# A change to a kernel

A Trainium2 kernel in raw Bass. Each change is traced through the code before it is run; then its result is given, and at the end why.

## The inputs

From the reference program:

~~~python
D_MODEL = 1024
BATCH = 1
SEQ = 512
DEPTH = 2
DEC_BATCH = 8
DEC_SEQ = 8
PAST_LEN = 2048
PAGE_SIZE = 128
N_EVEN = (DEPTH + 1) // 2
N_ODD = DEPTH // 2
EPS = 1e-6
CHUNK = 128
A_W = D_MODEL // 2
A_G = 4
A_C = A_W // A_G
B_W = D_MODEL // 2
HB = 8
NB = B_W // HB
W_LORA = 64
A_LORA = 64
G_LORA = 128
P_B = 3 * B_W + W_LORA + A_LORA + G_LORA
GN_EPS = 64e-5
C_W = D_MODEL // 2
NBLK = 8
BW = C_W // NBLK
CONV_W = 4
LRU_C = 8.0
H_D = 8
HD = 64
N_KV = 2
H_I = 8
D_I = 32
TOPK_MAX = 256
Q_BLOCK = 128
P_D = H_D * HD + 2 * N_KV * HD + H_I * D_I + D_I + H_I
ROPE_THETA = 500000.0
P_EVEN = 2 * A_W + P_B
P_ODD = 2 * C_W + P_D
MEM = 256
XH = 4
XHD = D_MODEL // XH
D_FF = ((8 * D_MODEL // 3 + 255) // 256) * 256
kernel_name = 'hybrid_gmlp_rwkv7_rglru_dsa_decode_step'
~~~

The reference program's inputs, by name, type and shape:

~~~text
x_prompt: float32 [1, 512, 1024]
x_sample: float32 [8, 8, 1024]
mem_prompt: float32 [1, 256, 1024]
state_rwkv: float32 [1, 8, 8, 64, 64]
state_rwkv_shift: float32 [1, 8, 1792]
state_lru_h: float32 [1, 8, 512]
state_lru_conv: float32 [1, 8, 3, 512]
cache_attn_k: float32 [1, 160, 128, 2, 64]
cache_attn_v: float32 [1, 160, 128, 2, 64]
cache_attn_kidx: float32 [1, 160, 128, 32]
cache_mem_k: float32 [2, 8, 256, 4, 256]
cache_mem_v: float32 [2, 8, 256, 4, 256]
page_table: int32 [8, 16]
norm_mix: float32 [2, 1024]
norm_x: float32 [2, 1024]
norm_mem: float32 [2, 1024]
norm_ffn: float32 [2, 1024]
norm_final: float32 [1024]
w_xq: float32 [2, 1024, 1024]
w_xk: float32 [2, 1024, 1024]
w_xv: float32 [2, 1024, 1024]
w_xo: float32 [2, 1024, 1024]
w_ff_gate: float32 [2, 1024, 2816]
w_ff_up: float32 [2, 1024, 2816]
w_ff_down: float32 [2, 2816, 1024]
e_w_in: float32 [1, 1024, 2816]
e_w_out: float32 [1, 1024, 1024]
a_ln_g: float32 [1, 512]
a_ln_b: float32 [1, 512]
a_ws: float32 [1, 4, 128, 128]
a_bs: float32 [1, 4, 128]
b_mu: float32 [1, 1792]
b_w0: float32 [1, 512]
b_wB: float32 [1, 64, 512]
b_a0: float32 [1, 512]
b_aB: float32 [1, 64, 512]
b_gB: float32 [1, 128, 512]
b_kk: float32 [1, 512]
b_ka: float32 [1, 512]
b_rk: float32 [1, 8, 64]
b_gn_g: float32 [1, 512]
b_gn_b: float32 [1, 512]
o_w_in: float32 [1, 1024, 2088]
o_w_out: float32 [1, 1024, 1024]
c_conv_w: float32 [1, 4, 512]
c_conv_b: float32 [1, 512]
c_wx: float32 [1, 8, 64, 64]
c_bx: float32 [1, 512]
c_wa: float32 [1, 8, 64, 64]
c_ba: float32 [1, 512]
c_lambda: float32 [1, 512]
~~~

## The kernel

This version passes the check below. Parts that the changes do not touch are left out, as marked.

~~~python
from contextlib import ExitStack
import numpy as np
import concourse.bass as bass
from concourse import mybir
ALU = mybir.AluOpType
ACT = mybir.ActivationFunctionType
F32 = mybir.dt.float32
I32 = mybir.dt.int32
F32R = mybir.dt.float32r
AX_X = mybir.AxisListType.X
ds = bass.ds
P = 128
D = 1024
KT = D // P
TP, NS, LS = 512, 8, 8
TS = NS * LS
T = TP + TS
HT = T // 2
# ... lines 19 to 21 left out
MEM = 256
XH, XHD = 4, 256
DFF = 2816
FT = DFF // P
# ... lines 26 to 32 left out
SLOTS = 4
SLOT = 1408
# ... lines 35 to 39 left out
EW_T, OW_T = 22, 17
CREDIT = 1
# ... lines 42 to 122 left out
NCONST = _n
class Chain:
    def __init__(self, eng, sem):
        self.eng, self.sem, self.n, self.k = eng, sem, 0, 0
    def __call__(self, ins):
# ... lines 128 to 130 left out
        self.eng.wait_ge(self.sem, self.n)
# ... lines 132 to 137 left out
class Gemm:
    blocks = 0
    outs = 0
    def __init__(self, src, n_out, kt, per_out=1):
        self.src, self.n_out, self.kt, self.per_out = src, n_out, kt, per_out
        self.g0, self.o0 = Gemm.blocks, Gemm.outs
# ... lines 144 to 147 left out
    def steps(self):
        at, left = 0, self.n
        if self.g0 == 0:
            yield 0, SLOTS, 1
            at, left = SLOTS, left - SLOTS
# ... lines 153 to 157 left out
def build(nc, a, out):
# ... lines 159 to 161 left out
    def S(name):
        if name not in sems:
            sems[name] = ctx.enter_context(nc.semaphore(name))
        return sems[name]
    with ctx:
        def sb(name, width):
            return ctx.enter_context(nc.sbuf_tensor(name, [P, width], F32))
        X = sb("X", KT * T)[:, :].rearrange("p (k t) -> p k t", k=KT)
        H = sb("H", KT * T)[:, :].rearrange("p (k t) -> p k t", k=KT)
        PJt = sb("PJ", EW_T * T)
        PJ = PJt[:, :].rearrange("p (k t) -> p k t", k=EW_T)
        PMt = sb("PM", 14 * T)
        PM = PMt[:, :].rearrange("p (k t) -> p k t", k=14)
        ring = sb("ring", SLOTS * SLOT)[:, :].rearrange("p (s n) -> p s n", s=SLOTS)
        cst = sb("cst", NCONST)
# ... lines 177 to 180 left out
        with nc.sbuf_tensor("SC", [P, 13720], F32) as SC:
            pass
        SPt = ctx.enter_context(nc.sbuf_tensor("split", [P, 2 * KT * T + 4 * D], F32R))
        HH = SPt[:, 0:KT * T].rearrange("p (k t) -> p k t", k=KT)
        HL = SPt[:, KT * T:2 * KT * T].rearrange("p (k t) -> p k t", k=KT)
        WH, WL = (SPt[:, 2 * KT * T + 2 * D * x:2 * KT * T + 2 * D * (x + 1)].rearrange("p (s n) -> p s n", s=2) for x in range(2))
        ps = ctx.enter_context(nc.psum_tensor("ps", [P, 8, 512], F32))
# ... lines 188 to 190 left out
        def G(name, k=0):
            o, _ = PCOL[name]
            return par[:, o + k:o + k + 1]
        def two(ap):
            return ap.rearrange("p (a b) -> p a b", a=2)
        def pair(b):
            return ps[:, b:b + 2, 0:HT]
        G_EIN = Gemm("w_ein", EW_T, KT)
        G_EOUT = Gemm("w_eout", KT, KT)
        layers = []
        G_MIX = [G_EIN, G_EOUT]
        plan = [G_EIN, G_EOUT]
        for l in range(2):
            if l == 1:
                G_OIN, G_OOUT = Gemm("w_oin", OW_T, KT), Gemm("w_oout", KT, KT)
                plan += [G_OIN, G_OOUT]
            g = dict(k=Gemm(f"w_xk{l}", KT, KT), v=Gemm(f"w_xv{l}", KT, KT), q=Gemm(f"w_xq{l}", KT, KT),
# ... lines 208 to 213 stand in the diff
            for at, k, reps in g.steps():
                def body(it):
                    for j in range(k):
                        b = g.g0 + at + j
                        if b >= SLOTS or reps > 1:
                            sp.wait_ge(S("block_done"), it * SLOTS + (b - SLOTS + 1))
                        sp.dma_start(ring[:, b % SLOTS, 0:w], src[it * SLOTS + (at + j)]).then_inc(S(f"slot{b % SLOTS}"), 16)
                if reps == 1:
                    body(0)
                else:
                    with sp.Fori(0, reps) as it:
                        body(it)
        def product(pe, g, rhs, norm=None):
            for at, k, reps in g.steps():
                def body(it):
                    for j in range(k):
                        b = g.g0 + at + j
                        o = g.o0 + (at + j) // g.per_out
                        sub = (at + j) % g.per_out
                        outs = SLOTS // g.per_out
                        pe.wait_ge(S(f"slot{b % SLOTS}"), it * 16 + 16 * (b // SLOTS + 1))
                        if sub == 0 and (o >= 2 or reps > 1):
                            pe.wait_ge(S("out_taken"), it * outs + (o - 1))
                        for kt in range(g.kt):
                            if norm is not None and at == 0 and j == 0:
                                pe.wait_ge(S("normed"), KT * norm + kt + 1)
                            for h in range(2):
                                mm = nc.tensor.matmul(ps[:, 2 * (o % 2) + h, 0:HT], ring[:, b % SLOTS, kt * P:(kt + 1) * P],
                                                      rhs[:, sub * g.kt + kt, h * HT:(h + 1) * HT],
                                                      start=(sub == 0 and kt == 0),
                                                      stop=(sub == g.per_out - 1 and kt == g.kt - 1))
                        mm.then_inc(S("block_done"), 1)
                if reps == 1:
                    body(0)
                else:
                    with pe.Fori(0, reps) as it:
                        body(it)
        def take(dve, g, dst, add):
            for at, k, reps in g.steps():
                def body(it):
                    for j in range(k):
                        if (at + j) % g.per_out != g.per_out - 1:
                            continue
                        b = g.g0 + at + j
                        o = (at + j) // g.per_out
                        bank = 2 * ((g.o0 + o) % 2)
                        dve.wait_ge(S("block_done"), it * SLOTS + (b + 1))
                        d = dst[:, ds(it * (SLOTS // g.per_out) + o, 1), :].rearrange("p o (a b) -> p (o a) b", a=2)
                        if add:
                            nc.vector.tensor_tensor(d, pair(bank), d, ALU.add).then_inc(S("out_taken"), 1)
                        else:
                            nc.vector.tensor_copy(d, pair(bank)).then_inc(S("out_taken"), 1)
                if reps == 1:
                    body(0)
# ... lines 268 to 273 stand in the diff
        def norm_act(act, n, x_ready):
            x_ready(act)
            for k in range(0, KT, 2):
                nc.scalar.activation(SQ[:, k, :], X[:, k, :], ACT.Square).then_inc(S("square_even"), 1)
            act.wait_ge(S("norm_sum"), n + 1)
            nc.scalar.activation(two(RMS), pair(4), ACT.Sqrt, bias=eps[:, 0:1], scale=1.0 / D).then_inc(S("norm_root"), 1)
        def norm_pe(pe, n):
            for k in range(KT):
                pe.wait_ge(S("square_odd" if k % 2 else "square_even"), 4 * n + k // 2 + 1)
                for h in range(2):
# ... lines 284 to 298 stand in the diff
        A_U = PJ[:, 0:4, :]
        A_SQ = PM[:, 0:4, :]
        A_MU = PM[:, 4, :]
        A_VT = PMt[:, 5 * T:5 * T + 5 * 512].rearrange("p (c n) -> p c n", c=5)
        WS = SC[:, 0:512].rearrange("p (g t) -> p g t", g=4)
        WSS = SC[0:TS, 512:768].rearrange("p (g t) -> p g t", g=4)
        BS = SC[0:1, 768:1280]
        BSS = SC[0:1, 1280:1536]
        def bc(ap, n):
            return ap.unsqueeze(1).broadcast_to([ap.shape[0], n, ap.shape[1]])
        def a_act(act):
            taken(G_EIN)(act)
# ... lines 311 to 313 left out
            nc.scalar.activation(two(A_MU), pair(6), ACT.Sqrt, bias=eps[:, 0:1], scale=1.0 / AW).then_inc(S("a_root"), 1)
        def column_sums(pe, src, bank, lhsT, n=4):
# ... lines 316 to 341 left out
        def a_dve(dve, link):
# ... lines 343 to 363 left out
            nc.vector.tensor_tensor(H[:, 0:4, 0:TP], A_U[:, :, 0:TP], ps[:, 0:4, :], ALU.mult).then_inc(S("a_out"), 1)
            nc.vector.tensor_tensor(H[:, 0:4, TP:T], A_U[:, :, TP:T],
                                    ps[:, 4, 0:4 * TS].rearrange("p (g t) -> p g t", g=4), ALU.mult).then_inc(S("a_out"), 1)
# ... lines 367 to 376 left out
        at = [0]
# ... lines 378 to 396 left out
        def b_pre_dve(dve, link):
# ... lines 398 to 407 left out
            nc.vector.tensor_tensor(seqs(d)[:, :, :, 0], SH0, seqs(s)[:, :, :, 0], ALU.subtract).then_inc(S("b_shift"), 1)
# ... lines 409 to 413 left out
            nc.vector.tensor_copy(SHO[:, :, 1:9], seqs(PB[:, :, TP:T])[:, :, :, LS - 1]).then_inc(S("b_shift"), 1)
# ... lines 415 to 419 left out
            for k in range(4):
                nc.vector.tensor_tensor_scan(LC[:, k, :], RESET, KD[:, k, :], 0.0, ALU.mult, ALU.add).then_inc(S("b_scan"), 1)
# ... lines 422 to 424 left out
            for k in range(4):
                nc.vector.tensor_scalar(KI[:, k, :], K[:, k, :], G("k_k", k), None, ALU.mult).then_inc(S("b_kk"), 1)
# ... lines 427 to 436 left out
            nc.vector.tensor_tensor(KD, LC, KD, ALU.subtract).then_inc(S("b_before"), 1)
# ... lines 438 to 445 left out
        def b_pre_act(act):
# ... lines 447 to 452 left out
            for k in range(4):
                nc.scalar.activation(two(KD[:, k, :]), pair(2 * k), ACT.Sigmoid, bias=G("w0", k)).then_inc(S("b_sig"), 1)
            act.wait_ge(S("b_products"), 2)
            for k in range(4):
                nc.scalar.activation(two(BI[:, k, :]), pair(2 * k), ACT.Sigmoid, bias=G("a0", k)).then_inc(S("b_sig"), 1)
# ... lines 458 to 465 left out
        def b_pre_pe(pe):
# ... lines 467 to 472 left out
            pe.wait_ge(S("a_out"), 2)
# ... lines 474 to 492 left out
        def spread(dst, src, mask=None):
# ... lines 494 to 497 left out
        def mm4(bank, lhsT, rhs, start=True, stop=True):
# ... lines 499 to 566 left out
        def chunk_act(act, n, levels, sample):
            act.wait_ge(S("c_turned"), n + 1)
            nc.scalar.activation(TM.rearrange("p x q n -> p x (q n)"), ps[:, 0:4, :], ACT.Copy).then_inc(S("c_tm"), 1)
            for l in range(1, levels):
                for s, qs in enumerate(STREAMS):
                    act.wait_ge(S("c_ymm"), 2 * (5 * n + l) + (s - 1))
                    nc.scalar.activation(Yb[:, qs], stream(3 * s, s), ACT.Copy).then_inc(S("c_y"), 1)
            act.wait_ge(S("c_w1mm"), n + 1)
            nc.scalar.activation(W1, banks(6), ACT.Copy).then_inc(S("c_w1"), 1)
# ... lines 576 to 578 left out
            nc.scalar.activation(KD[:, :, ds(n * 64, 64)], ps[:, 5, 0:256].rearrange("p (q t) -> p q t", q=4),
                                 ACT.Copy).then_inc(S("c_yout"), 1)
# ... lines 581 to 585 left out
        def spread_x(x, n, k):
            spread(XB[:, x], (KD, BI, KI, V)[x][:, :, ds(n * 64 + 64 * k, 64)]).then_inc(S("c_spread"), 1)
        def chunk_rest(n, k):
            nc.vector.tensor_copy(RDc, RD[:, :, ds(n * 64 + 64 * k, 64)]).then_inc(S("c_spread"), 1)
            nc.vector.tensor_copy(PC, LC[:, :, ds(n * 64 + (64 * k + 63), 1)].rearrange("p q o -> p (q o)"))\
              .then_inc(S("c_spread"), 1)
        def chunk_dve(dve, n, levels, sample, link):
# ... lines 593 to 597 left out
            nc.vector.tensor_tensor(MTb, bc(C("ident"), 4), MTb, ALU.subtract).then_inc(S("c_mt0"), 1)
# ... lines 599 to 604 left out
            for l in range(1, levels):
                if not sample and 2 <= l < 6:
                    spread_x(l - 2, n, 1)
                for s, qs in enumerate(STREAMS):
                    dve.wait_ge(S("c_mm"), 2 * (5 * n + l) + (s - 1))
                    nc.vector.tensor_tensor(MTb[:, qs], MTb[:, qs], stream(3 * s + 1, s), ALU.subtract).then_inc(S("c_inverse"), 1)
                    nc.vector.tensor_tensor(Mb[:, qs], Mb[:, qs], stream(3 * s + 2, s), ALU.subtract).then_inc(S("c_inverse"), 1)
# ... lines 612 to 646 left out
        def sample_state_dve(dve, link):
            dve.wait_ge(S("c_w1"), NRC + 1)
            with dve.Fori(0, NS) as b:
# ... lines 650 to 653 left out
                spread(Sbb, S0[:, ds(b, 1), :, :].rearrange("p o q n -> p (o q) n")).then_inc(S("s_operands"), 1)
# ... lines 655 to 674 left out
        def b_post_dve(dve, link):
# ... lines 676 to 689 left out
            link(nc.vector.tensor_tensor(RD, RD, KD, ALU.add))
            nc.vector.tensor_tensor(RD, RD, GT, ALU.mult).then_inc(S("b_out"), 1)
# ... lines 692 to 694 left out
            head_sums(KD).then_inc(S("b_products"), 1)
            pe.wait_ge(S("b_ysq"), 1)
            head_sums(RD).then_inc(S("b_products"), 1)
            pe.wait_ge(S("b_root"), 2)
            pe.wait_ge(S("b_bonus"), 4)
            head_sums(LC).then_inc(S("b_products"), 1)
        def b_post_act(act):
# ... lines 702 to 710 stand in the diff
        XQ = PJ[:, 0:8, :]
        SKt, SVt = PJt[:, 8 * T:8 * T + 4096], PMt[:, 0:4096]
        SKs = [SKt[:, 2048 * i:2048 * (i + 1)].rearrange("p (k m) -> p k m", k=KT) for i in range(2)]
        SVs = [SVt[:, 2048 * i:2048 * (i + 1)].rearrange("p (j n) -> p j n", j=2) for i in range(2)]
        XP = PMt[:, 4096:5120].rearrange("p (i m) -> p i m", i=4)
        XPT = PMt[:, 5120:6144].rearrange("p (j q) -> p j q", j=2)
        XQS = PMt[:, 6144:7168].rearrange("p (d q) -> p d q", d=2)
        XVS = PMt[:, 7168:7680].rearrange("p (j n) -> p j n", j=2)
        XST = PMt[:, 7680:7700]
        YQZ = [SC[:, 10752 + 256 * i:10752 + 256 * (i + 1)].rearrange("p (k c) -> p k c", k=KT) for i in range(2)]
        YP = [SC[0:32, 11264 + 256 * i:11264 + 256 * (i + 1)] for i in range(2)]
        YPT = [SC[:, 11776 + 64 * i:11776 + 64 * (i + 1)].rearrange("p (j c) -> p j c", j=2) for i in range(2)]
        YST = SC[0:32, 11904:11912]
        XSC = XHD ** -0.5
        def mem_act(act, l):
            act.wait_ge(S("mem_in"), 16 * (l + 1))
            nc.scalar.activation(MSQ, MR, ACT.Square).then_inc(S("m_square"), 1)
            act.wait_ge(S("m_sum"), l + 1)
            nc.scalar.activation(RM, ps[:, 6, 0:MEM], ACT.Sqrt, bias=eps[:, 0:1], scale=1.0 / D).then_inc(S("m_root"), 1)
# ... lines 730 to 740 left out
        def memory_product(pe, g, keys):
            for at, k, reps in g.steps():
                def body(it):
                    for j in range(k):
                        b = g.g0 + at + j
                        o = g.o0 + at + j
                        pe.wait_ge(S(f"slot{b % SLOTS}"), it * 16 + 16 * (b // SLOTS + 1))
                        pe.wait_ge(S("out_taken"), it * SLOTS + (o - 1))
                        bank = ps[:, 2 * (o % 2), 0:MEM]
                        for half in range(1 if keys else 2):
                            for kt in range(KT):
                                w = ring[:, b % SLOTS, kt * P:(kt + 1) * P]
                                if keys:
                                    mm = nc.tensor.matmul(bank, w, MN[:, kt, :], start=(kt == 0), stop=(kt == KT - 1))
                                else:
                                    mm = nc.tensor.matmul(bank[:, half * P:(half + 1) * P], MN[:, kt, half * P:(half + 1) * P],
                                                          w, start=(kt == 0), stop=(kt == KT - 1))
                        mm.then_inc(S("block_done"), 1)
# ... lines 759 to 761 left out
        def memory_take(dve, g, keys):
            for at, k, reps in g.steps():
                with dve.Fori(0, reps) as it:
                    for j in range(k):
                        b = g.g0 + at + j
                        dve.wait_ge(S("block_done"), it * SLOTS + (b + 1))
                        bank = ps[:, 2 * ((g.o0 + at + j) % 2), 0:MEM]
                        if keys:
                            d = MK[:, ds(it * SLOTS + (at + j), 1), :].rearrange("p o m -> p (o m)")
                            nc.vector.tensor_copy(d, bank).then_inc(S("out_taken"), 1)
                        else:
# ... lines 773 to 778 stand in the diff
            pool.wait_ge(S("out_taken"), layers[l]["q"].o1)
            with pool.Fori(0, XH) as h:
                n = h + 4 * l
                pool.wait_ge(S("x_logits"), n + CREDIT)
                nc.gpsimd.tensor_copy(XQS, XQ[:, ds(h * 2, 2), 0:TP]).then_inc(S("x_q"), 1)
                for i in range(2):
                    pool.wait_ge(S("y_logits"), h * 2 + max(8 * l + i - 1, 0) + CREDIT)
                    for hh in range(XH):
                        q = XQ[:, 2 * hh:2 * hh + 2, ds(h * (2 * LS) + (TP + i * LS), LS)]
                        nc.gpsimd.tensor_copy(YQZ[i][:, 2 * hh:2 * hh + 2, LS * hh:LS * hh + LS], q).then_inc(S("y_q"), 1)
                pool.wait_ge(S("x_outmm"), n + CREDIT)
                nc.gpsimd.tensor_copy(XVS, MV[:, :, ds(h * XHD, XHD)]).then_inc(S("x_v"), 1)
        def cross_pe(pe, l):
# ... lines 792 to 801 left out
            def y_logits(h, i):
# ... lines 803 to 806 left out
                pe.wait_ge(S("y_out"), h * 2 + 8 * l + CREDIT)
# ... lines 808 to 811 left out
            def turn(h, last):
# ... lines 813 to 824 left out
                pe.wait_ge(S("x_out"), n * 2 + CREDIT)
# ... lines 826 to 847 left out
            pe.wait_ge(S("out_taken"), layers[l]["q"].o1)
# ... lines 849 to 852 left out
        def cross_dve(dve, l, link):
# ... lines 854 to 864 left out
            def turn(h, last):
# ... lines 866 to 885 left out
                for i in range(2):
# ... lines 887 to 889 left out
                    nc.vector.tensor_copy(H[:, :, ds(h * (2 * LS) + (TP + i * LS), LS)], o).then_inc(S("y_out"), 1)
# ... lines 891 to 896 left out
        def cross_act(act, l):
# ... lines 898 to 910 left out
            def turn(h, last):
                y_exp(h, 0)
                if not last:
# ... lines 914 to 916 left out
                for d in range(2):
                    nc.scalar.activation(H[:, ds(h * 2 + d, 1), 0:TP].rearrange("p o t -> p (o t)"), ps[:, 4 + d, :], ACT.Copy)\
                      .then_inc(S("x_out"), 1)
            x_exp(0, 0)
            with act.Fori(0, XH - 1) as h:
                turn(h, False)
# ... lines 923 to 1009 stand in the diff
        CA = SC[:, 0:4 * T].rearrange("p (k t) -> p k t", k=4)
        WXA = SC[:, 2304:3328].rearrange("p (x k n) -> p x k n", x=2, k=4)
        LH0 = SC[:, 3328:3360].rearrange("p (k b) -> p k b", k=4)
        LCV = SC[:, 3360:3456].rearrange("p (k b j) -> p k b j", k=4, b=NS)
        LS8, LU, LR, LP = (SC[:, 3456 + 4 * i:3460 + 4 * i] for i in range(4))
        CO = SC[:, 3480:3480 + 4 * 27].rearrange("p (k n) -> p k n", k=4)
        HO = SC[:, 3600:3636].rearrange("p (k n) -> p k n", k=4)
        def c_dve(dve, link):
            taken(G_OIN)(dve)
# ... lines 1019 to 1023 left out
            for k in range(4):
# ... lines 1025 to 1028 left out
                for j in (2, 1, 0):
                    d = 3 - j
                    for o, i in ((XC[:, k, d:TP], XI[:, k, 0:TP - d]), (xs[:, :, d:LS], xi[:, :, 0:LS - d]),
                                 (xs[:, :, 0:d], LCV[:, k, :, j:3])):
                        nc.vector.scalar_tensor_tensor(o, i, w(j), o, ALU.mult, ALU.add).then_inc(S("l_tap"), 1)
# ... lines 1034 to 1068 left out
            nc.vector.tensor_copy(HO[:, :, 1:9], seqs(XC[:, :, TP:T])[:, :, :, LS - 1]).then_inc(S("l_h_out"), 1)
            dve.wait_ge(S("l_decay"), 10)
            nc.vector.tensor_tensor(H[:, 0:4, :], XC, GP, ALU.mult).then_inc(S("l_out"), 1)
        def c_act(act):
# ... lines 1073 to 1075 left out
            for x, (dst, bias) in enumerate(((GX, "bx"), (GA, "ba"))):
                act.wait_ge(S("l_gates"), x + 1)
                for k in range(4):
                    nc.scalar.activation(two(dst[:, k, :]), pair(2 * k), ACT.Sigmoid, bias=G(bias, k)).then_inc(S("l_sig"), 1)
# ... lines 1080 to 1102 left out
        at[0] = 0
# ... lines 1104 to 1156 left out
        def d_rope_dve(dve, link):
# ... lines 1158 to 1162 left out
            nc.vector.tensor_tensor(Q1, Q1, RT, ALU.add).then_inc(S("d_roped"), 1)
# ... lines 1164 to 1172 left out
            nc.vector.tensor_tensor(two(KR), pair(6), two(ROT[:, 2, :]), ALU.mult).then_inc(S("d_roped"), 1)
# ... lines 1174 to 1273 left out
        def d_prompt_dve(dve, link):
# ... lines 1275 to 1281 left out
            with dve.Fori(0, 4) as g:
                link.enter(g, 4 * 2)
                for i in range(4):
# ... lines 1285 to 1299 left out
                    dst = H[:, ds(g + 4, 1), i * P:w].rearrange("p o t -> p (o t)")
                    nc.vector.tensor_copy(dst, ps[:, 4, 0:P]).then_inc(S("p_out"), 1)
# ... lines 1302 to 1315 left out
        def pages_in(sp):
# ... lines 1317 to 1326 left out
            def kv(b, i, again):
# ... lines 1328 to 1335 left out
                for g, pg in enumerate(numbers):
                    sp.dma_start(VS[i][:, g, :], a["pool_v"][ds(pg, 1)].rearrange("o n d -> (o n) d")).then_inc(S(f"pv{i}"), 16)
# ... lines 1338 to 1350 left out
        def d_index_pool(pool):
            nc.gpsimd.memset(WSs, 0.0).then_inc(S("zeroed"), 1)
            pool.wait_ge(S("zeroed"), 3)
            with pool.Fori(0, NS) as b:
# ... lines 1355 to 1357 left out
                nc.gpsimd.tensor_copy(KNb, KR[0:32, ds(b * LS + TP, LS)]).then_inc(S("t_copy"), 1)
                nc.gpsimd.tensor_copy(WSs[:, 0:TS], WSB[:, ds(b, 1), :].rearrange("p o t -> p (o t)")).then_inc(S("t_copy"), 1)
        def d_index_pe(pe):
            pe.wait_ge(S("i_relu"), len(blocks))
            def add(b, i, c, first):
# ... lines 1363 to 1404 left out
        def d_index_dve(dve, link):
            dve.wait_ge(S("t_sum"), 5 * NS + CREDIT)
            nc.vector.tensor_copy(SS[:, 0:PAST].rearrange("p (c n) -> p c n", c=4), ps[0:TS, 2:6, :]).then_inc(S("d_ready"), 1)
            nc.vector.tensor_tensor(SS[:, PAST:LK], ps[0:TS, 6, 0:LS], C("causal_n")[0:TS], ALU.add).then_inc(S("d_ready"), 1)
            dve.wait_ge(S("d_ready"), 8)
        def d_sample_pool(pool):
            nc.gpsimd.memset(QB, 0.0).then_inc(S("zeroed"), 1)
            pool.wait_ge(S("zeroed"), 4)
            with pool.Fori(0, NS) as b:
                pool.wait_ge(S("u_logits"), b + CREDIT)
                for v in range(2):
                    r = slice(64 * v, 64 * v + 64)
                    nc.gpsimd.tensor_copy(QB[r, 32 * v:32 * v + 32].rearrange("p (g t) -> p g t", g=4),
                                          Q1[r, :, ds(b * LS + TP, LS)]).then_inc(S("u_copy"), 1)
                nc.gpsimd.tensor_copy(MRb, C("mask_rows")[0:TS, ds(b * 64, 64)]).then_inc(S("u_copy"), 1)
                pool.wait_ge(S("u_outmm"), b + CREDIT)
                nc.gpsimd.tensor_copy(VNb, VN[:, ds(b, 1), :].rearrange("p o d -> p (o d)")).then_inc(S("u_copy"), 1)
        def d_sample_pe(pe):
# ... lines 1423 to 1432 left out
            def outputs(b, i):
# ... lines 1434 to 1442 left out
                pe.wait_ge(S("u_out"), b * 2 + 2 * i + CREDIT)
# ... lines 1444 to 1457 left out
        def d_sample_dve(dve, link):
# ... lines 1459 to 1466 left out
            def rest(b, last):
# ... lines 1468 to 1477 left out
                for v in range(2):
                    r = slice(64 * v, 64 * v + 64)
                    nc.vector.tensor_copy(H[r, 4:8, ds(b * LS + TP, LS)],
                                          ps[r, 7, 64 + 32 * v:96 + 32 * v].rearrange("p (g t) -> p g t", g=4)).then_inc(S("u_out"), 1)
# ... lines 1482 to 1495 left out
        LD = layers
        RES = [lambda e: e.wait_ge(S("x_in"), 16), taken(G_EOUT), taken(LD[0]["o"]), taken(LD[0]["d"]), taken(G_OOUT),
               taken(LD[1]["o"]), taken(LD[1]["d"])]
        GAINS = ["mix0", "x0", "ffn0", "mix1", "x1", "ffn1", "final"]
        block = ctx.enter_context(nc.Block())
        def normed(eng, n):
            eng.wait_ge(S("normed"), KT * (n + 1))
        @block.sync
        def _(sp):
            sp.dma_start(X, a["x"]).then_inc(S("x_in"), 16)
# ... lines 1506 to 1521 left out
            for l in range(2):
                if l == 1:
                    weights_in(sp, G_OIN)
                    pages_in(sp)
                    weights_in(sp, G_OOUT)
                for k in ("k", "v", "q"):
                    weights_in(sp, LD[l][k])
                cache_in(l)
                for k in ("o", "gu", "d"):
                    weights_in(sp, LD[l][k])
        @block.gpsimd
        def _(pool):
            nc.gpsimd.memset(ones[:, :], 1.0).then_inc(S("consts_set"), 1)
            for name in CREDITED:
# ... lines 1536 to 1543 stand in the diff
                pool.dma_start(dst, a[name]).then_inc(S("b_in"), 16)
            pool.dma_start(PT[:, :], a["table"]).then_inc(S("b_in"), 16)
            pool.wait_ge(S("cst_in"), 16)
            pool.wait_ge(S("a_normed"), 1)
            pool.dma_start(out["cv"], A_V[:, :, TP:T]).then_inc(S("cv_stored"), 16)
            with pool.Fori(0, NRC) as n:
                chunk_pool(pool, n, LEVELS, False)
            chunk_pool(pool, NRC, 3, True)
            pool.wait_ge(S("b_shift"), LS + 2)
            pool.dma_start(out["sh"], SHO).then_inc(S("b_stored"), 16)
            pool.wait_ge(S("s_state"), NS)
            pool.dma_start(out["rs"], S0).then_inc(S("b_stored"), 16)
            for hh in range(2):
                r = slice(64 * hh, 64 * hh + 64)
# ... lines 1558 to 1563 stand in the diff
                pool.dma_start(out["mv"][l], MV).then_inc(S("m_stored"), 16)
# ... lines 1565 to 1574 stand in the diff
                pool.dma_start(out["v"], V1).then_inc(S("d_stored"), 16)
                pool.wait_ge(S("l_h_out"), 2)
                pool.dma_start(out["h"], HO).then_inc(S("c_stored"), 16)
                pool.wait_ge(S("d_ready"), 6)
                pool.dma_start(out["k"], K1).then_inc(S("d_stored"), 16)
                pool.dma_start(out["ki"], KR[0:32]).then_inc(S("d_stored"), 16)
                d_index_pool(pool)
                d_prompt_pool(pool)
                d_sample_pool(pool)
                pool.wait_ge(S("c_stored"), 32)
                pool.wait_ge(S("d_stored"), 48)
                pool.wait_ge(S("u_out"), 2 * NS + CREDIT)
            normed(pool, 6)
            pool.dma_start(out["y"], H).then_inc(S("y_stored"), 16)
            pool.wait_ge(S("y_stored"), 16)
# ... lines 1590 to 1621 stand in the diff
                memory_product(pe, LD[l]["k"], True)
# ... lines 1623 to 1667 stand in the diff
            b_pre_dve(dve, link)
            for x in range(4):
                spread_x(x, 0, 0)
            chunk_rest(0, 0)
            with dve.Fori(0, NRC) as n:
                link.enter(n, 1 + 2)
                chunk_dve(dve, n, LEVELS, False, link)
            link.leave(NRC)
# ... lines 1676 to 1702 stand in the diff
    v = np.asarray(v)
    return np.ascontiguousarray(v.reshape(v.shape[0] // P, P, *v.shape[1:]).swapaxes(0, 1))
def blocks_of(w, kt):
    k, n = w.shape
    b = w.reshape(k // (kt * P), kt, P, n // P, P).transpose(3, 0, 2, 1, 4)
    return np.ascontiguousarray(b).reshape(-1, P, kt * P)
B_COLS = np.concatenate([np.arange(0, 512), np.arange(576, 1600), np.arange(512, 576), np.arange(1600, 1792)])
HEADS = np.concatenate([np.r_[64 * j:64 * j + 64, 64 * (4 + j):64 * (4 + j) + 64] for j in range(4)])
def kernel(**i):
# ... lines 1712 to 1754 left out
    s0 = i["state_rwkv"][0].reshape(NS, 4, 2, 64, 64)
# ... lines 1756 to 1809 left out
~~~

## The check

Each version is built for the chip and then run in the instruction-level simulator with its race detector on. The run must end, and the outputs must be finite and agree with the reference within bounds. A version can fail by a data race, a semaphore race, a deadlock, NaN or inf, wrong values, a read of memory that it has not written, or a refusal by the build. The simulator fills memory that was never written with NaN and refuses most reads of bytes that still belong to an earlier tile.

## Change 1, to the kernel above

~~~diff
--- before.py
+++ after.py
@@ -208,6 +208,11 @@
                      o=Gemm(f"w_xo{l}", KT, KT), gu=Gemm(f"w_gu{l}", 2 * FT, KT), d=Gemm(f"w_d{l}", KT, FT // 2, 2))
             layers.append(g)
             plan += list(g.values())
+        split_in_order = [G_EIN, G_EOUT, layers[0]["o"], layers[0]["gu"], G_OIN, G_OOUT, layers[1]["o"], layers[1]["gu"]]
+        blocks_split = 0
+        for n, g in enumerate(split_in_order):
+            g.s0, g.h0 = blocks_split, KT * n
+            blocks_split += g.n
         def weights_in(sp, g):
             src = a[g.src]
             w = g.kt * P
@@ -268,6 +273,84 @@
                 else:
                     with dve.Fori(0, reps) as it:
                         body(it)
+        def rounds(eng, g, body):
+            at = 0
+            if g.g0 == 0:
+                for c in range(4):
+                    body(0, c)
+                at = 4
+            reps = (g.n - 2 - at) // 4
+            with eng.Fori(0, reps) as it:
+                for c in range(at, at + 4):
+                    body(it, c)
+            for c in range(at + 4 * reps, g.n):
+                body(0, c)
+        def split_product(pe, g, free=None):
+            def body(it, c):
+                o = g.o0 + c
+                pe.wait_ge(S("w_low"), it * 4 + (g.s0 + c + 1))
+                if free:
+                    free(it, c)
+                elif o >= 2:
+                    pe.wait_ge(S("out_taken"), it * 4 + (o - 1))
+                for kt in range(KT):
+                    if c == 0:
+                        pe.wait_ge(S("h_low"), g.h0 + kt + 1)
+                    w = slice(kt * P, (kt + 1) * P)
+                    for n, (lhsT, rhs) in enumerate(((WL, HH), (WH, HL), (WH, HH))):
+                        for h in range(2):
+                            mm = nc.tensor.matmul(ps[:, 2 * (o % 2) + h, 0:HT], lhsT[:, c % 2, w], rhs[:, kt, h * HT:(h + 1) * HT],
+                                                  start=(kt == 0 and n == 0), stop=(kt == KT - 1 and n == 2))
+                mm.then_inc(S("block_done"), 1)
+            rounds(pe, g, body)
+        def high(act, g, it, c):
+            b = g.g0 + c
+            act.wait_ge(S(f"slot{b % SLOTS}"), it * 16 + 16 * (b // SLOTS + 1))
+            if b >= 2:
+                act.wait_ge(S("block_done"), it * 4 + (b - 1))
+            nc.scalar.activation(WH[:, c % 2, :], ring[:, b % SLOTS, 0:D], ACT.Copy).then_inc(S("w_high"), 1)
+        def low(dve, g, it, c):
+            dve.wait_ge(S("w_high"), it * 4 + (g.s0 + c + 1))
+            nc.vector.tensor_tensor(WL[:, c % 2, :], ring[:, (g.g0 + c) % SLOTS, 0:D], WH[:, c % 2, :], ALU.subtract)\
+              .then_inc(S("w_low"), 1)
+        def split_high(act, g, ready=None, step=None):
+            for c in range(2):
+                high(act, g, 0, c)
+            for k in range(KT):
+                if ready:
+                    ready(k)
+                nc.scalar.activation(HH[:, k, :], H[:, k, :], ACT.Copy).then_inc(S("h_high"), 1)
+            def body(it, c):
+                act.wait_ge(S("block_done"), it * 4 + (g.g0 + c + 1))
+                if step:
+                    step(it, c)
+                if not (isinstance(it, int) and c + 2 >= g.n):
+                    high(act, g, it, c + 2)
+            rounds(act, g, body)
+        def low_tile(dve, g, k):
+            dve.wait_ge(S("h_high"), g.h0 + k + 1)
+            nc.vector.tensor_tensor(HL[:, k, :], H[:, k, :], HH[:, k, :], ALU.subtract).then_inc(S("h_low"), 1)
+        def split_low(dve, g):
+            low(dve, g, 0, 0)
+            for k in range(KT):
+                low_tile(dve, g, k)
+            low(dve, g, 0, 1)
+        def split_take(dve, g, dst=None, add=False, step=None):
+            def take_one(it, c):
+                bank = 2 * ((g.o0 + c) % 2)
+                dve.wait_ge(S("block_done"), it * 4 + (g.g0 + c + 1))
+                d = dst[:, ds(it * 4 + c, 1), :].rearrange("p o (a b) -> p (o a) b", a=2)
+                if add:
+                    nc.vector.tensor_tensor(d, pair(bank), d, ALU.add).then_inc(S("out_taken"), 1)
+                else:
+                    nc.vector.tensor_copy(d, pair(bank)).then_inc(S("out_taken"), 1)
+            def body(it, c):
+                (step or take_one)(it, c)
+                if not (isinstance(it, int) and c + 2 >= g.n):
+                    low(dve, g, it, c + 2)
+            rounds(dve, g, body)
+        def normed_tiles(act, n):
+            return lambda k: act.wait_ge(S("normed"), KT * n + k + 1)
         SQ = PM[:, 0:KT, :]
         RMS = PM[:, KT, :]
         RINV = PM[:, KT + 1, :]
@@ -284,15 +367,22 @@
                     mm = nc.tensor.matmul(ps[:, 4 + h, 0:HT], ones[:, :], SQ[:, k, h * HT:(h + 1) * HT],
                                           start=(k == 0), stop=(k == KT - 1))
             mm.then_inc(S("norm_sum"), 1)
-        def norm_dve(dve, n, x_ready, gain, link):
+        def norm_dve(dve, n, x_ready, gain, link, g=None):
             x_ready(dve)
             for k in range(1, KT, 2):
                 nc.vector.tensor_tensor(SQ[:, k, :], X[:, k, :], X[:, k, :], ALU.mult).then_inc(S("square_odd"), 1)
             dve.wait_ge(S("norm_root"), n + 1)
             link(nc.vector.reciprocal(RINV, RMS))
-            for k in range(KT):
-                nc.vector.scalar_tensor_tensor(H[:, k, :], X[:, k, :], G(gain, k), RINV, ALU.mult, ALU.mult)\
-                  .then_inc(S("normed"), 1)
+            if g:
+                low(dve, g, 0, 0)
+            for k in range(KT + 1):
+                if k < KT:
+                    nc.vector.scalar_tensor_tensor(H[:, k, :], X[:, k, :], G(gain, k), RINV, ALU.mult, ALU.mult)\
+                      .then_inc(S("normed"), 1)
+                if g and k:
+                    low_tile(dve, g, k - 1)
+            if g:
+                low(dve, g, 0, 1)
         def taken(g):
             return lambda eng: eng.wait_ge(S("out_taken"), g.o1)
         A_V = PJ[:, 4:8, :]
@@ -702,9 +792,9 @@
             act.wait_ge(S("b_products"), 6)
             nc.scalar.activation(LC.rearrange("p k (a b) -> p (k a) b", a=2), all_banks, ACT.Sqrt, bias=eps[:, 1:2],
                                  scale=1.0 / 64).then_inc(S("b_root"), 1)
-        MR = SC[:, 0:2048].rearrange("p (k m) -> p k m", k=KT)
-        MSQ = SC[:, 2048:4096].rearrange("p (k m) -> p k m", k=KT)
-        RM, RMI = SC[:, 4096:4352], SC[:, 4352:4608]
+        MR = PMt[:, 10 * T:10 * T + 2048].rearrange("p (k m) -> p k m", k=KT)
+        MSQ = PJt[:, 0:2048].rearrange("p (k m) -> p k m", k=KT)
+        RM, RMI = PJt[:, 2048:2304], PJt[:, 2304:2560]
         MN = SC[:, 4608:6656].rearrange("p (k m) -> p k m", k=KT)
         MK = SC[:, 6656:8704].rearrange("p (k m) -> p k m", k=KT)
         MV = SC[:, 8704:10752].rearrange("p (j n) -> p j n", j=2)
@@ -773,6 +863,7 @@
                             d = MV[:, :, ds(it * (SLOTS * P) + (at + j) * P, P)]
                             nc.vector.tensor_copy(d, bank.rearrange("p (j n) -> p j n", j=2)).then_inc(S("out_taken"), 1)
         def cross_pool(pool, l):
+            taken([G_EOUT, G_OOUT][l])(pool)
             for i in range(2):
                 nc.gpsimd.memset(YQZ[i], 0.0).then_inc(S("zeroed"), 1)
             pool.wait_ge(S("zeroed"), 4 * l + 2)
@@ -923,87 +1014,27 @@
             turn(XH - 1, True)
         HG = PJ
         SGt = PMt[:, 0:2 * T].rearrange("p (j t) -> p j t", j=2)
-        GUB = 2 * FT
-        GUI = GUB // 4
-        def split_product(pe, l):
-            g = layers[l]["gu"]
-            with pe.Fori(0, GUI) as it:
-                for c in range(4):
-                    o = g.o0 + c
-                    pe.wait_ge(S("w_low"), it * 4 + (GUB * l + c + 1))
-                    if c % 2 == 0:
-                        pe.wait_ge(S("silu"), it * 2 + (FT * l + c // 2) + CREDIT)
-                    else:
-                        pe.wait_ge(S("out_taken"), it * 4 + (o - 1))
-                    for kt in range(KT):
-                        if c == 0:
-                            pe.wait_ge(S("h_low"), KT * l + kt + 1)
-                        w = slice(kt * P, (kt + 1) * P)
-                        for n, (lhsT, rhs) in enumerate(((WL, HH), (WH, HL), (WH, HH))):
-                            for h in range(2):
-                                mm = nc.tensor.matmul(ps[:, 2 * (o % 2) + h, 0:HT], lhsT[:, c % 2, w], rhs[:, kt, h * HT:(h + 1) * HT],
-                                                      start=(kt == 0 and n == 0), stop=(kt == KT - 1 and n == 2))
-                    mm.then_inc(S("block_done"), 1)
-        def high(act, l, it, c):
-            b = layers[l]["gu"].g0 + c
-            act.wait_ge(S(f"slot{b % SLOTS}"), it * 16 + 16 * (b // SLOTS + 1))
-            act.wait_ge(S("block_done"), it * 4 + (b - 1))
-            nc.scalar.activation(WH[:, c % 2, :], ring[:, b % SLOTS, 0:D], ACT.Copy).then_inc(S("w_high"), 1)
-        def low(dve, l, it, c):
-            b = layers[l]["gu"].g0 + c
-            dve.wait_ge(S("w_high"), it * 4 + (GUB * l + c + 1))
-            nc.vector.tensor_tensor(WL[:, c % 2, :], ring[:, b % SLOTS, 0:D], WH[:, c % 2, :], ALU.subtract)\
-              .then_inc(S("w_low"), 1)
-        def silu_act(act, l):
-            g = layers[l]["gu"]
-            act.wait_ge(S("m_stored"), 32 * (l + 1))
-            for c in range(2):
-                high(act, l, 0, c)
-            for k in range(KT):
-                act.wait_ge(S("normed"), KT * (2 + 3 * l) + k + 1)
-                nc.scalar.activation(HH[:, k, :], H[:, k, :], ACT.Copy).then_inc(S("h_high"), 1)
-            def four(it, last):
-                for c in range(4):
-                    act.wait_ge(S("block_done"), it * 4 + (g.g0 + c + 1))
-                    if c % 2 == 0:
-                        nc.scalar.activation(two(SGt[:, c // 2, :]), pair(2 * ((g.o0 + c) % 2)), ACT.Silu).then_inc(S("silu"), 1)
-                    if not (last and c >= 2):
-                        high(act, l, it, c + 2)
-            with act.Fori(0, GUI - 1) as it:
-                four(it, False)
-            four(GUI - 1, True)
-        def hidden_dve(dve, l):
-            g = layers[l]["gu"]
-            def four(it, last):
-                for c in range(4):
-                    if c % 2:
-                        dve.wait_ge(S("silu"), it * 2 + (FT * l + c // 2 + 1) + CREDIT)
-                        dve.wait_ge(S("block_done"), it * 4 + (g.g0 + c + 1))
-                        d = HG[:, ds(it * 2 + c // 2, 1), :].rearrange("p o (a b) -> p (o a) b", a=2)
-                        nc.vector.tensor_tensor(d, pair(2 * ((g.o0 + c) % 2)), two(SGt[:, c // 2, :]), ALU.mult)\
-                          .then_inc(S("out_taken"), 2)
-                    if not (last and c >= 2):
-                        low(dve, l, it, c + 2)
-            with dve.Fori(0, GUI - 1) as it:
-                four(it, False)
-            four(GUI - 1, True)
-        def ffn_norm_dve(dve, l, link):
-            n = 2 + 3 * l
-            RES[n](dve)
-            for k in range(1, KT, 2):
-                nc.vector.tensor_tensor(SQ[:, k, :], X[:, k, :], X[:, k, :], ALU.mult).then_inc(S("square_odd"), 1)
-            dve.wait_ge(S("norm_root"), n + 1)
-            link(nc.vector.reciprocal(RINV, RMS))
-            low(dve, l, 0, 0)
-            for k in range(KT + 1):
-                if k < KT:
-                    nc.vector.scalar_tensor_tensor(H[:, k, :], X[:, k, :], G(GAINS[n], k), RINV, ALU.mult, ALU.mult)\
-                      .then_inc(S("normed"), 1)
-                if k:
-                    dve.wait_ge(S("normed"), KT * n + k)
-                    dve.wait_ge(S("h_high"), KT * l + k)
-                    nc.vector.tensor_tensor(HL[:, k - 1, :], H[:, k - 1, :], HH[:, k - 1, :], ALU.subtract).then_inc(S("h_low"), 1)
-            low(dve, l, 0, 1)
+        def gate_step(act, g, l):
+            def step(it, c):
+                if c % 2 == 0:
+                    nc.scalar.activation(two(SGt[:, c // 2 % 2, :]), pair(2 * ((g.o0 + c) % 2)), ACT.Silu).then_inc(S("silu"), 1)
+            return step
+        def hidden_step(dve, g, l):
+            def step(it, c):
+                if c % 2:
+                    dve.wait_ge(S("silu"), it * 2 + (FT * l + c // 2 + 1) + CREDIT)
+                    dve.wait_ge(S("block_done"), it * 4 + (g.g0 + c + 1))
+                    d = HG[:, ds(it * 2 + c // 2, 1), :].rearrange("p o (a b) -> p (o a) b", a=2)
+                    nc.vector.tensor_tensor(d, pair(2 * ((g.o0 + c) % 2)), two(SGt[:, c // 2 % 2, :]), ALU.mult)\
+                      .then_inc(S("out_taken"), 2)
+            return step
+        def gate_free(pe, g, l):
+            def free(it, c):
+                if c % 2 == 0:
+                    pe.wait_ge(S("silu"), it * 2 + (FT * l + c // 2) + CREDIT)
+                else:
+                    pe.wait_ge(S("out_taken"), it * 4 + (g.o0 + c - 1))
+            return free
         Q1, K1, V1, QI, KW = PJ[:, 8:12, :], PJ[:, 12, :], PJ[:, 13, :], PJ[:, 14:16, :], PJ[:, 16, :]
         GP, XI = PJ[:, 0:4, :], PJ[:, 4:8, :]
         XC, GX, GA = PM[:, 0:4, :], PM[:, 4:8, :], PM[:, 8:12, :]
@@ -1536,8 +1567,9 @@
                 pool.sem_inc(S(name), CREDIT)
             for j, v in enumerate((EPS, GN_EPS, 1e-12)):
                 nc.gpsimd.memset(eps[:, j:j + 1], v).then_inc(S("consts_set"), 1)
+            pool.dma_start(cst[:, :], a["cst"]).then_inc(S("cst_in"), 16)
+            taken(G_EIN)(pool)
             nc.gpsimd.memset(Sb, 0.0).then_inc(S("consts_set"), 1)
-            pool.dma_start(cst[:, :], a["cst"]).then_inc(S("cst_in"), 16)
             for dst, name in ((WS, "ws"), (WSS, "wss"), (BS, "bs"), (BSS, "bss")):
                 pool.dma_start(dst, a[name]).then_inc(S("a_in"), 16)
             for dst, name in ((LORA, "lora"), (SH0, "sh0"), (RESET, "reset"), (S0, "s0")):
@@ -1558,6 +1590,8 @@
                 pool.dma_start(out["rp"][hh], Sb[r, :, r]).then_inc(S("b_stored"), 16)
             pool.wait_ge(S("b_stored"), 64)
             for l in range(2):
+                if l == 0:
+                    pool.wait_ge(S("b_out"), 1)
                 pool.dma_start(MR, a["mem"]).then_inc(S("mem_in"), 16)
                 cross_pool(pool, l)
                 pool.dma_start(out["mk"][l], MK).then_inc(S("m_stored"), 16)
@@ -1565,10 +1599,9 @@
                 pool.wait_ge(S("m_stored"), 32 * (l + 1))
                 if l == 1:
                     break
-                taken(LD[0]["gu"])(pool)
+                taken(G_OIN)(pool)
                 for dst, name in ((WXA, "wxa"), (LH0, "lh0"), (LCV, "lcv")):
                     pool.dma_start(dst, a[name]).then_inc(S("lru_in"), 16)
-                taken(G_OIN)(pool)
                 pool.dma_start(ROT, a["rot"]).then_inc(S("rotary_in"), 16)
                 pool.wait_ge(S("l_conv_out"), 1 + NS)
                 pool.dma_start(out["conv"], CO).then_inc(S("c_stored"), 16)
@@ -1590,32 +1623,31 @@
             pool.wait_ge(S("cv_stored"), 16)
         @block.tensor
         def _(pe):
-            pe.wait_ge(S("consts_set"), 5)
+            pe.wait_ge(S("consts_set"), 4)
             norm_pe(pe, 0)
-            product(pe, G_EIN, H, norm=0)
+            split_product(pe, G_EIN)
             pe.wait_ge(S("cst_in"), 16)
             a_pe(pe)
             b_pre_pe(pe)
+            pe.wait_ge(S("consts_set"), 5)
             turn_pe(pe, 0, 0)
             with pe.Fori(0, NRC) as n:
                 chunk_pe(pe, n, LEVELS, False)
             chunk_pe(pe, NRC, 3, True)
             sample_state_pe(pe)
             b_post_pe(pe)
-            pe.wait_ge(S("b_out"), 1)
-            product(pe, G_EOUT, H)
+            split_product(pe, G_EOUT)
             for l in range(2):
                 if l == 1:
                     norm_pe(pe, 3)
-                    product(pe, G_OIN, H, norm=3)
+                    split_product(pe, G_OIN)
                     c_pe(pe)
                     d_rope_pe(pe)
                     d_score_pe(pe)
                     d_index_pe(pe)
                     d_prompt_pe(pe)
                     d_sample_pe(pe)
-                    pe.wait_ge(S("u_out"), 2 * NS + CREDIT)
-                    product(pe, G_OOUT, H)
+                    split_product(pe, G_OOUT)
                 mem_pe(pe, l)
                 norm_pe(pe, 1 + 3 * l)
                 pe.wait_ge(S("m_normed"), KT * (l + 1))
@@ -1623,45 +1655,56 @@
                 memory_product(pe, LD[l]["v"], False)
                 product(pe, LD[l]["q"], H, norm=1 + 3 * l)
                 cross_pe(pe, l)
-                pe.wait_ge(S("x_out"), 8 * (l + 1) + CREDIT)
-                pe.wait_ge(S("y_out"), NS * (l + 1) + CREDIT)
-                product(pe, LD[l]["o"], H)
+                split_product(pe, LD[l]["o"])
                 norm_pe(pe, 2 + 3 * l)
-                split_product(pe, l)
+                split_product(pe, LD[l]["gu"], gate_free(pe, LD[l]["gu"], l))
                 taken(LD[l]["gu"])(pe)
                 product(pe, LD[l]["d"], HG)
             norm_pe(pe, 6)
         @block.scalar
         def _(act):
-            act.wait_ge(S("consts_set"), 5)
+            act.wait_ge(S("consts_set"), 4)
             norm_act(act, 0, RES[0])
             act.wait_ge(S("par_in"), 16)
+            split_high(act, G_EIN, normed_tiles(act, 0))
             a_act(act)
             b_pre_act(act)
             with act.Fori(0, NRC) as n:
                 chunk_act(act, n, LEVELS, False)
             chunk_act(act, NRC, 3, True)
             b_post_act(act)
+            act.wait_ge(S("b_stored"), 64)
+            act.wait_ge(S("a_out"), 2)
+            act.wait_ge(S("b_out"), 1)
+            split_high(act, G_EOUT)
             for l in range(2):
                 if l == 1:
                     norm_act(act, 3, RES[3])
+                    split_high(act, G_OIN, normed_tiles(act, 3))
                     c_act(act)
                     d_score_act(act)
                     d_index_act(act)
                     d_prompt_act(act)
                     d_sample_act(act)
+                    act.wait_ge(S("p_out"), 16 + CREDIT)
+                    act.wait_ge(S("u_out"), 2 * NS + CREDIT)
+                    split_high(act, G_OOUT)
                 mem_act(act, l)
                 norm_act(act, 1 + 3 * l, RES[1 + 3 * l])
                 cross_act(act, l)
+                act.wait_ge(S("m_stored"), 32 * (l + 1))
+                act.wait_ge(S("x_out"), 8 * (l + 1) + CREDIT)
+                act.wait_ge(S("y_out"), NS * (l + 1) + CREDIT)
+                split_high(act, LD[l]["o"])
                 norm_act(act, 2 + 3 * l, RES[2 + 3 * l])
-                silu_act(act, l)
+                split_high(act, LD[l]["gu"], normed_tiles(act, 2 + 3 * l), gate_step(act, LD[l]["gu"], l))
             norm_act(act, 6, RES[6])
         @block.vector
         def _(dve):
             link = Chain(dve, S("vector_chain"))
             dve.wait_ge(S("par_in"), 16)
-            norm_dve(dve, 0, RES[0], GAINS[0], link)
-            take(dve, G_EIN, PJ, False)
+            norm_dve(dve, 0, RES[0], GAINS[0], link, G_EIN)
+            split_take(dve, G_EIN, PJ)
             dve.wait_ge(S("cst_in"), 16)
             dve.wait_ge(S("consts_set"), 5)
             a_dve(dve, link)
@@ -1676,27 +1719,30 @@
             chunk_dve(dve, NRC, 3, True, link)
             sample_state_dve(dve, link)
             b_post_dve(dve, link)
-            take(dve, G_EOUT, X, True)
+            split_low(dve, G_EOUT)
+            split_take(dve, G_EOUT, X, True)
             for l in range(2):
                 if l == 1:
-                    norm_dve(dve, 3, RES[3], GAINS[3], link)
-                    take(dve, G_OIN, PJ, False)
+                    norm_dve(dve, 3, RES[3], GAINS[3], link, G_OIN)
+                    split_take(dve, G_OIN, PJ)
                     c_dve(dve, link)
                     d_rope_dve(dve, link)
                     d_score_dve(dve, link)
                     d_index_dve(dve, link)
                     d_prompt_dve(dve, link)
                     d_sample_dve(dve, link)
-                    take(dve, G_OOUT, X, True)
+                    split_low(dve, G_OOUT)
+                    split_take(dve, G_OOUT, X, True)
                 mem_dve(dve, l, link)
                 norm_dve(dve, 1 + 3 * l, RES[1 + 3 * l], GAINS[1 + 3 * l], link)
                 memory_take(dve, LD[l]["k"], True)
                 memory_take(dve, LD[l]["v"], False)
                 take(dve, LD[l]["q"], XQ, False)
                 cross_dve(dve, l, link)
-                take(dve, LD[l]["o"], X, True)
-                ffn_norm_dve(dve, l, link)
-                hidden_dve(dve, l)
+                split_low(dve, LD[l]["o"])
+                split_take(dve, LD[l]["o"], X, True)
+                norm_dve(dve, 2 + 3 * l, RES[2 + 3 * l], GAINS[2 + 3 * l], link, LD[l]["gu"])
+                split_take(dve, LD[l]["gu"], step=hidden_step(dve, LD[l]["gu"], l))
                 take(dve, LD[l]["d"], X, True)
             norm_dve(dve, 6, RES[6], GAINS[6], link)
 def tiles(v):
~~~

### Trace

1. Hunks in order.
- `split_in_order` gives each split Gemm `s0` (blocks split) and `h0` (8 per Gemm).
- New `rounds`, `split_product`, `high`, `low`, `split_high`, `split_low`, `split_take`: WH, WL, HH, HL, PSUM banks 0-3, `w_high`, `w_low`, `h_high`, `h_low`.
- `norm_dve` takes an optional Gemm.
- MR moves to PMt, MSQ/RM/RMI to PJt.
- `cross_pool` waits for EOUT or OOUT.
- The old gate code becomes `gate_step`, `hidden_step`, `gate_free`.
- Pool: `Sb` memset and SC loads come after `taken(G_EIN)`; `b_out` wait before MR; LRU loads after `taken(G_OIN)`.
- The engine blocks call the new functions; `consts_set` waits become 4.

2. Layout. SC is released by `with ... as SC: pass` and "split" is then allocated, 2*8*576+4096 = 13312 floats, so both evidently share addresses. HH is SC 0:4608, HL 4608:9216, WH 9216:11264, WL 11264:13312. Every new split Gemm therefore overwrites SC contents. That is the main question.

3. Do the counters follow execution order? Execution is EIN, EOUT, o0, gu0, OIN, OOUT, o1, gu1, exactly the list. EIN: s0=0, h0=0; EOUT: s0=22, h0=8; o0: s0=30, h0=16; gu0: s0=38, h0=24. OIN is built by the time the list is read. The counts agree.

4. `rounds`. EIN, n=22: straight 0-3, reps=(22-2-4)//4=4 over c=4..7, tail 20,21. At the last trip c=7 is block 19 and prefetches 21; the tail skips. EOUT, n=8: reps=1, tail 4-7, of which 6 and 7 skip. OIN, n=17: reps=3, tail 12-16, prefetching 14, 15, 16. gu, n=44: reps=10, tail 40-43. Prefetch covers each block once.

5. Handshake, EIN. ACT writes blocks 0 and 1 (`b >= 2` skips the wait), then waits `normed`. DVE subtracts block 0, writes H tile k, then takes tile k-1 after `h_high` k. PE waits `w_low` 1 and `h_low` 1..8, and increments `block_done` to 1. ACT sees 1 and writes block 2 into WH[0]; its wait is b-1=1. DVE evacuates block 0, then writes WL[0] after `w_high` 3. No cycle appears.
Middle: EIN it=2, c=5 is block 13; `out_taken` wait is 8+4=12, releasing bank 2 from block 11. Slot wait is 32+16*2=64, the fourth load of slot 1, which is right.

6. Was a wait lost in `norm_dve`? The former `dve.wait_ge(S("normed"), KT * n + k)` is gone. `h_high` for tile k follows ACT's own wait on `normed` KT*n+k+1, so DVE's read of H is ordered through ACT. Likewise `hidden_step` does nothing for even c before `low` overwrites WL; `w_high` of c+2 came after ACT saw `block_done` of c. That closes it.

7. Gate. `SGt[:, c // 2 % 2, :]` gives 0,1 in the loop and 0,1 for c=40,42. HG index at tail c=43 is 21, the last of 22. Silu at c=4 rewrites SGt[0]: PE block 3 waited `out_taken` o0+2, which is DVE's read at c=1. Ordered.

8. EIN against SC preloads. `consts_set` gets one from ones, three from eps, a fifth from the `Sb` memset, now after `taken(G_EIN)`. Waits of 4 meet only the first four, since the fifth depends on PE's output. PE waits 5 before `turn_pe`; DVE waits 5 before `a_dve`. The const DMA is issued before the pool blocks, and the a/b loads come after it. No circular wait.

9. EOUT. ACT waits `b_stored` 64 (sh, rs, two rp), `a_out` 2 and `b_out` 1, then writes WH and HH. PE has lost its `b_out` wait, but its first matmul needs `w_low`, which follows `w_high`. Banks 0-3 used in part B are released by the same chain, because `b_out` ends DVE's part B and ACT's own reads come earlier on its queue.

10. MR. PMt floats 5760:7808; PM has 8064. SQ, RMS, RINV end at 10T=5760, so norms do not touch it. XP, XQS, XVS, XST (up to 7700) overlap, but they are written after `q` is taken, and MN was made before `k`. At l=0 the load waits `b_out`; at l=1 pool has waited `u_out` 2*NS+1, after DVE's sample work. MSQ, RM and RMI take PJ 0:2560, MSQ and RM written by ACT after EOUT or OOUT. A_V's stored columns start at 2304+512=2816, so `cv` is not hit; XQ comes later.

11. MN, MK, MV, YQZ over HL, WH, WL. DVE writes MN after it evacuated the whole Gemm. Pool's YQZ memset is in WH/WL and now waits for EOUT/OOUT. Before `o`, ACT waits `m_stored` 32(l+1), `x_out` 8(l+1)+1, `y_out` 8(l+1)+1; 4 heads times 2 gives 8 each. So MK, MV, YQZ and YPT are dead when `high` starts, and the m_stored wait no longer needed before silu has moved here.

12. OIN and OOUT. WXA, LH0, LCV load after OIN is taken, since SC 2304:3456 is HH. ACT waits `p_out` 16+CREDIT: 4 times 4 increments. Is `p_out` in CREDITED? That list is left out; its siblings `x_out`, `y_out`, `u_out` carry the credit. ACT has no printed `l_out` wait for H[0:4]; DVE writes it long before `u_out`, and the Trainium skill's VectorE queue is strict FIFO. The waiters of `l_out` are left out. `pages_in` destinations and guards are left out too: pages could start during OIN's last blocks if they lay in SC.

13. PSUM. Split products use banks 0-3, norms 4 and 5, the memory norm's sum 6. Each kt=0, n=0 matmul starts its own bank and both halves lie in separate banks, so the Trainium skill's zero region clears nothing of the other half.

14. Weighing. No printed line leaves an access open. The riskiest new access is ACT's WH/HH write over SC at EOUT and `o`, closed by `act.wait_ge(S("b_stored"), 64)`, `b_out` and `m_stored`. The remaining risk sits in unseen lines: page loads, `l_out`, and the credit for `p_out`. The forecast is a pass.

Verdict before the run: it passes the check (chance of passing: 70 in 100).

### Result

The version passed the check.

## Why change 1 passed

A near version failed with a data race:

~~~text
RaceCondition: Single-core race (core 0)
WRITE(SC) without proper synchronization with prior op WRITE(split) which is Activation instruction #165, but this WRITE is only synchronized with Activation instructions through #163.
Prior Instruction I-9977 : ACT Activation wait:S[block_done]>=22 out=[dt.float32r@split_set+10240:[[13312, 128], [1, 1024]]] in=[dt.float32@ring_set+4224:[[5632, 128], [1, 1024]], 0, 1, 0] func=ActivationFunctionType.Copy  update:S[w_high]++1
Current Instruction I-3221 :  PL Memset out=[dt.float32@SC_set+10752:[[13720, 128], [1, 256]]] mode=Const constant=0  update:S[zeroed]++1
~~~

From that version to this one:

~~~diff
--- before.py
+++ after.py
@@ -864,4 +864,5 @@
                             nc.vector.tensor_copy(d, bank.rearrange("p (j n) -> p j n", j=2)).then_inc(S("out_taken"), 1)
         def cross_pool(pool, l):
+            taken([G_EOUT, G_OOUT][l])(pool)
             for i in range(2):
                 nc.gpsimd.memset(YQZ[i], 0.0).then_inc(S("zeroed"), 1)
~~~

The weak place is Pool's `nc.gpsimd.memset(YQZ[i], 0.0)`. The message's prior write is to `split` and its current write to `SC`, and it reports them as overlapping. `WH` starts at 9216, so `WH[:, 1]` is 10240:11264. `YQZ[0]` is 10752:11008 and `YQZ[1]` is 11008:11264, both inside it.

The message fits exactly. ACT instruction I-9977 writes split+10240 from ring+4224 (slot 3) after `block_done`>=22. That is `high` for block 23: `b - 1` is 22 and 23 % 4 is 3, so c=1 of `G_EOUT`, whose first block is 22. Pool's I-3221 memsets SC+10752. Pool had waited for `b_out`, but ACT waits for `b_out` too before `split_high(act, G_EOUT)`, so the two then run side by side. Pool was synchronized with ACT only through #163, and the write is #165.

`taken([G_EOUT, G_OOUT][l])(pool)` closes it. `out_taken` reaches `G_EOUT.o1` only after DVE has evacuated every output. Each output needs PE's `block_done`, which needs `w_low`, which needs ACT's `w_high`. So every `WH` write and matmul read of that Gemm precedes the memset. The `G_OOUT` case at l=1 has the same shape; the message shows only EOUT. The ordering rule comes from the message, the layout from the code.

On a chip. No chip run of this version is shown, and a pass in the simulator leaves that open.

The trace in hindsight. The forecast was right. Step 11 decided it: "now waits for EOUT/OOUT" is the line the near version lacks.

Step 10 is false in "XP, XQS, XVS, XST (up to 7700) overlap": `XP` is 4096:5120, below MR's 5760; `XPT`, 5120:6144, which the step does not name, overlaps along with the other three.

Step 11 is false in "YQZ memset is in WH/WL": 10752:11264 lies wholly in `WH`; `WL` starts at 11264.

Step 14 picks ACT's write over SC as the riskiest access; the near run shows the Pool write that follows it.

The pass settles, for the simulator, step 12's doubts on `p_out`'s credit, `l_out` and the page loads. Steps 2, 8 and 12 leaned on left-out lines or an inferred address.

To carry over. When a new split buffer shares addresses with scratch, check the next user of that scratch on every other engine for a wait on the completion of the Gemm using the buffer, not only on the stage before it.
